# Rework of the lead-in to the expert visits: first token-tile modulation moved wholly to ScalarE, with gate rows, weight splits and table warm-up reordered

A Trainium2 kernel in raw Bass, reviewed for correctness before it was run.

## The reference

~~~python
import jax, jax.numpy as jnp
from jax import lax
import numpy as np
D_MODEL = 1024
BATCH = 1
SEQ = 256
DEPTH = 2
N_MIXERS = 3
Q_BLOCK = 128
ROPE_THETA = 500000.0
EPS = 1e-6
MAX_POS_OFFSET = 4096
SB_HEADS = 8
SB_HEAD_DIM = D_MODEL // SB_HEADS
MLA_HEADS = 8
MLA_Q_LORA = 256
MLA_KV_LORA = 128
MLA_NOPE_DIM = 128
MLA_ROPE_DIM = 64
MLA_V_DIM = D_MODEL // MLA_HEADS
DSA_HEADS = 8
DSA_KV_HEADS = 2
DSA_HEAD_DIM = 128
DSA_ROT_DIM = DSA_HEAD_DIM // 4
IDX_HEADS = 8
IDX_DIM = 64
IDX_ROT_DIM = IDX_DIM // 4
DSA_TOPK_MAX = 256
DSA_IN_WIDTH = (DSA_HEADS * DSA_HEAD_DIM + 2 * DSA_KV_HEADS * DSA_HEAD_DIM
                + IDX_HEADS * IDX_DIM + IDX_DIM + IDX_HEADS)
D_FF = 2816
N_EXPERTS = 8
TOP_K = 2
D_FF_EXPERT = 1408
kernel_name = 'hybrid_sb_mla_dsa_moe_adaln'
def _n_layers_of(period, phase):
    return len(range(phase, DEPTH, period))
def _rmsnorm(x, g):
    xf = x.astype(jnp.float32)
    y = xf * lax.rsqrt(jnp.mean(xf * xf, axis=-1, keepdims=True) + EPS)
    return (y * g.astype(jnp.float32)).astype(x.dtype)
def _rope_tables(positions, rot_dim):
    inv_freq = ROPE_THETA ** (-jnp.arange(0, rot_dim, 2, dtype=jnp.float32) / rot_dim)
    ang = positions.astype(jnp.float32)[..., None] * inv_freq
    return jnp.cos(ang), jnp.sin(ang)
def _apply_rope(x, cos, sin):
    rot = 2 * cos.shape[-1]
    if x.ndim == 4:
        cos, sin = cos[:, :, None, :], sin[:, :, None, :]
    xr = x[..., :rot].astype(jnp.float32)
    x1, x2 = xr[..., :rot // 2], xr[..., rot // 2:]
    xr = jnp.concatenate([x1 * cos - x2 * sin, x2 * cos + x1 * sin], axis=-1).astype(x.dtype)
    return jnp.concatenate([xr, x[..., rot:]], axis=-1)
def _swiglu(h, w_gu, w_down):
    a, b = jnp.split(h @ w_gu, 2, axis=-1)
    return (jax.nn.silu(a) * b) @ w_down
def _stick_breaking(h, w_in, w_out):
    B, S, _ = h.shape
    q, k, v = jnp.split((h @ w_in).reshape(B, S, 3 * SB_HEADS, SB_HEAD_DIM), 3, axis=2)
    scale = SB_HEAD_DIM ** -0.5
    outs = []
    for start in range(0, S, Q_BLOCK):
        end = start + Q_BLOCK
        z = jnp.einsum('bqhd,bkhd->bhqk', q[:, start:end], k[:, :end]).astype(jnp.float32) * scale
        mask = jnp.arange(end)[None, :] < jnp.arange(start, end)[:, None]
        log_beta = jax.nn.log_sigmoid(z)
        log_fail = jnp.where(mask, jax.nn.log_sigmoid(-z), 0.0)
        tail = lax.cumsum(log_fail, axis=3, reverse=True) - log_fail
        a = jnp.where(mask, jnp.exp(log_beta + tail), 0.0)
        outs.append(jnp.einsum('bhqk,bkhd->bqhd', a.astype(v.dtype), v[:, :end]))
    o = jnp.concatenate(outs, axis=1).reshape(B, S, SB_HEADS * SB_HEAD_DIM)
    return o @ w_out
def _causal_softmax_attention(q, k, v, scale):
    S = q.shape[1]
    outs = []
    for start in range(0, S, Q_BLOCK):
        end = start + Q_BLOCK
        s = jnp.einsum('bqhd,bkhd->bhqk', q[:, start:end], k[:, :end]).astype(jnp.float32) * scale
        mask = jnp.arange(end)[None, :] <= jnp.arange(start, end)[:, None]
        p = jax.nn.softmax(jnp.where(mask, s, -jnp.inf), axis=-1)
        outs.append(jnp.einsum('bhqk,bkhd->bqhd', p.astype(v.dtype), v[:, :end]))
    return jnp.concatenate(outs, axis=1)
def _mla(h, cos, sin, w_in, g_q, w_q_up, g_kv, w_kv_up, w_out):
    B, S, _ = h.shape
    c_q, c_kv, k_rope = jnp.split(h @ w_in, [MLA_Q_LORA, MLA_Q_LORA + MLA_KV_LORA], axis=-1)
    q = (_rmsnorm(c_q, g_q) @ w_q_up).reshape(B, S, MLA_HEADS, MLA_NOPE_DIM + MLA_ROPE_DIM)
    q_nope, q_rope = jnp.split(q, [MLA_NOPE_DIM], axis=-1)
    kv = (_rmsnorm(c_kv, g_kv) @ w_kv_up).reshape(B, S, MLA_HEADS, MLA_NOPE_DIM + MLA_V_DIM)
    k_nope, v = jnp.split(kv, [MLA_NOPE_DIM], axis=-1)
    q_rope = _apply_rope(q_rope, cos, sin)
    k_rope = _apply_rope(k_rope, cos, sin)
    q = jnp.concatenate([q_nope, q_rope], axis=-1)
    k = jnp.concatenate([k_nope, jnp.broadcast_to(k_rope[:, :, None, :], (B, S, MLA_HEADS, MLA_ROPE_DIM))], axis=-1)
    o = _causal_softmax_attention(q, k, v, (MLA_NOPE_DIM + MLA_ROPE_DIM) ** -0.5)
    return o.reshape(B, S, MLA_HEADS * MLA_V_DIM) @ w_out
def _dsa(h, cos_a, sin_a, cos_i, sin_i, w_in, g_kidx, w_out):
    B, S, _ = h.shape
    widths = [DSA_HEADS * DSA_HEAD_DIM, DSA_KV_HEADS * DSA_HEAD_DIM, DSA_KV_HEADS * DSA_HEAD_DIM,
              IDX_HEADS * IDX_DIM, IDX_DIM]
    cuts = [int(i) for i in np.cumsum(widths)]
    q, k, v, q_idx, k_idx, w_idx = jnp.split(h @ w_in, cuts, axis=-1)
    q = _apply_rope(q.reshape(B, S, DSA_HEADS, DSA_HEAD_DIM), cos_a, sin_a)
    k = _apply_rope(k.reshape(B, S, DSA_KV_HEADS, DSA_HEAD_DIM), cos_a, sin_a)
    v = v.reshape(B, S, DSA_KV_HEADS, DSA_HEAD_DIM)
    q_idx = _apply_rope(q_idx.reshape(B, S, IDX_HEADS, IDX_DIM), cos_i, sin_i)
    k_idx = _apply_rope(_rmsnorm(k_idx, g_kidx), cos_i, sin_i)
    w_idx = w_idx.astype(jnp.float32) * (IDX_HEADS ** -0.5)
    n_sel = min(DSA_TOPK_MAX, S // 4)
    group = DSA_HEADS // DSA_KV_HEADS
    gather = jax.vmap(lambda t, i: t[i])
    outs = []
    for start in range(0, S, Q_BLOCK):
        end = start + Q_BLOCK
        n_keys = min(S, max(end, n_sel))
        q_pos = jnp.arange(start, end)
        logits = jnp.einsum('bqhd,bkd->bqhk', q_idx[:, start:end], k_idx[:, :n_keys]).astype(jnp.float32) * IDX_DIM ** -0.5
        score = jnp.einsum('bqhk,bqh->bqk', jax.nn.relu(logits), w_idx[:, start:end])
        score = jnp.where(jnp.arange(n_keys)[None, None, :] <= q_pos[None, :, None], score, -jnp.inf)
        _, sel = lax.top_k(score, n_sel)
        valid = sel <= q_pos[None, :, None]
        k_sel = gather(k, sel)
        v_sel = gather(v, sel)
        qg = q[:, start:end].reshape(B, Q_BLOCK, DSA_KV_HEADS, group, DSA_HEAD_DIM)
        s = jnp.einsum('bqgnd,bqkgd->bqgnk', qg, k_sel).astype(jnp.float32) * DSA_HEAD_DIM ** -0.5
        p = jax.nn.softmax(jnp.where(valid[:, :, None, None, :], s, -jnp.inf), axis=-1)
        o = jnp.einsum('bqgnk,bqkgd->bqgnd', p.astype(v.dtype), v_sel)
        outs.append(o.reshape(B, Q_BLOCK, DSA_HEADS * DSA_HEAD_DIM))
    return jnp.concatenate(outs, axis=1) @ w_out
def _moe(h, w_router, b_router, w_gu, w_down):
    logits = (h @ w_router).astype(jnp.float32) + b_router.astype(jnp.float32)
    top_vals, top_idx = lax.top_k(logits, TOP_K)
    top_w = jax.nn.softmax(top_vals, axis=-1)
    gates = jnp.sum(jax.nn.one_hot(top_idx, N_EXPERTS, dtype=jnp.float32) * top_w[..., None], axis=-2)
    out = jnp.zeros_like(h)
    for e in range(N_EXPERTS):
        out = out + gates[..., e:e + 1].astype(h.dtype) * _swiglu(h, w_gu[e], w_down[e])
    return out
def setup_inputs(seed: int = 0) -> dict:
    key = jax.random.key(seed)
    keys = iter(jax.random.split(key, 40))
    def nrm(shape, scale):
        return jax.random.normal(next(keys), shape, jnp.float32) * scale
    def gain(shape):
        return 1.0 + nrm(shape, 0.02)
    d = D_MODEL
    n_a, n_b, n_c = _n_layers_of(N_MIXERS, 0), _n_layers_of(N_MIXERS, 1), _n_layers_of(N_MIXERS, 2)
    n_dense, n_moe = _n_layers_of(2, 0), _n_layers_of(2, 1)
    x = nrm((BATCH, SEQ, d), 1.0)
    c = nrm((BATCH, d), 1.0)
    offset = jax.random.randint(next(keys), (BATCH, 1), 0, MAX_POS_OFFSET, dtype=jnp.int32)
    positions = offset + jnp.arange(SEQ, dtype=jnp.int32)[None, :]
    return {
        'x': x,
        'c': c,
        'positions': positions,
        'ada_w': nrm((DEPTH, d, 6 * d), 0.5 * d ** -0.5),
        'ada_b': nrm((DEPTH, 6 * d), 0.02),
        'norm_g': gain((DEPTH, 4, d)),
        'sb_w_in': nrm((n_a, d, 3 * SB_HEADS * SB_HEAD_DIM), d ** -0.5),
        'sb_w_out': nrm((n_a, SB_HEADS * SB_HEAD_DIM, d), (SB_HEADS * SB_HEAD_DIM) ** -0.5),
        'mla_w_in': nrm((n_b, d, MLA_Q_LORA + MLA_KV_LORA + MLA_ROPE_DIM), d ** -0.5),
        'mla_g_q': gain((n_b, MLA_Q_LORA)),
        'mla_w_q_up': nrm((n_b, MLA_Q_LORA, MLA_HEADS * (MLA_NOPE_DIM + MLA_ROPE_DIM)), MLA_Q_LORA ** -0.5),
        'mla_g_kv': gain((n_b, MLA_KV_LORA)),
        'mla_w_kv_up': nrm((n_b, MLA_KV_LORA, MLA_HEADS * (MLA_NOPE_DIM + MLA_V_DIM)), MLA_KV_LORA ** -0.5),
        'mla_w_out': nrm((n_b, MLA_HEADS * MLA_V_DIM, d), (MLA_HEADS * MLA_V_DIM) ** -0.5),
        'dsa_w_in': nrm((n_c, d, DSA_IN_WIDTH), d ** -0.5),
        'dsa_g_kidx': gain((n_c, IDX_DIM)),
        'dsa_w_out': nrm((n_c, DSA_HEADS * DSA_HEAD_DIM, d), (DSA_HEADS * DSA_HEAD_DIM) ** -0.5),
        'ffn_w_gu': nrm((n_dense, d, 2 * D_FF), d ** -0.5),
        'ffn_w_down': nrm((n_dense, D_FF, d), D_FF ** -0.5),
        'moe_w_router': nrm((n_moe, d, N_EXPERTS), d ** -0.5),
        'moe_b_router': nrm((n_moe, N_EXPERTS), 0.01),
        'moe_w_gu': nrm((n_moe, N_EXPERTS, d, 2 * D_FF_EXPERT), d ** -0.5),
        'moe_w_down': nrm((n_moe, N_EXPERTS, D_FF_EXPERT, d), D_FF_EXPERT ** -0.5),
    }
def reference(x, c, positions, ada_w, ada_b, norm_g, sb_w_in, sb_w_out, mla_w_in, mla_g_q,
              mla_w_q_up, mla_g_kv, mla_w_kv_up, mla_w_out, dsa_w_in, dsa_g_kidx, dsa_w_out,
              ffn_w_gu, ffn_w_down, moe_w_router, moe_b_router, moe_w_gu, moe_w_down):
    cond = jax.nn.silu(c)
    cos_m, sin_m = _rope_tables(positions, MLA_ROPE_DIM)
    cos_a, sin_a = _rope_tables(positions, DSA_ROT_DIM)
    cos_i, sin_i = _rope_tables(positions, IDX_ROT_DIM)
    counters = [0, 0, 0]
    for layer in range(DEPTH):
        mod = (cond @ ada_w[layer] + ada_b[layer])[:, None, :]
        sh_m, sc_m, g_m, sh_f, sc_f, g_f = jnp.split(mod, 6, axis=-1)
        gn = norm_g[layer]
        h = _rmsnorm(x, gn[0]) * (1.0 + sc_m) + sh_m
        kind = layer % N_MIXERS
        j = counters[kind]
        counters[kind] += 1
        if kind == 0:
            y = _stick_breaking(h, sb_w_in[j], sb_w_out[j])
        elif kind == 1:
            y = _mla(h, cos_m, sin_m, mla_w_in[j], mla_g_q[j], mla_w_q_up[j], mla_g_kv[j],
                     mla_w_kv_up[j], mla_w_out[j])
        else:
            y = _dsa(h, cos_a, sin_a, cos_i, sin_i, dsa_w_in[j], dsa_g_kidx[j], dsa_w_out[j])
        x = x + g_m * _rmsnorm(y, gn[1])
        h = _rmsnorm(x, gn[2]) * (1.0 + sc_f) + sh_f
        f = layer // 2
        if layer % 2 == 0:
            y = _swiglu(h, ffn_w_gu[f], ffn_w_down[f])
        else:
            y = _moe(h, moe_w_router[f], moe_b_router[f], moe_w_gu[f], moe_w_down[f])
        x = x + g_f * _rmsnorm(y, gn[3])
    return x
_drawn_inputs = setup_inputs
def setup_inputs(seed=0):
    import zlib
    import numpy as np
    out = dict(_drawn_inputs(seed))
    spreads = {}
    factors = {'mla_g_q': 5.632, 'mla_g_kv': 3.383, 'moe_b_router': 3.139}
    for name, (base, spread) in spreads.items():
        noise = np.random.default_rng([zlib.crc32(name.encode()), seed]).standard_normal(out[name].shape)
        drawn = base * np.exp(spread * noise) if base else spread * noise
        out[name] = __import__('jax').numpy.asarray(drawn.astype(out[name].dtype))
    for name, factor in factors.items():
        out[name] = (out[name] * factor).astype(out[name].dtype)
    return out
~~~

## The kernel before

This version passed the check below.

Parts that the change does not touch are left out, as marked.

~~~python
from contextlib import ExitStack
import concourse.bass as bass
from concourse import mybir
F32 = mybir.dt.float32
F32R = mybir.dt.float32r
I32 = mybir.dt.int32
ALU = mybir.AluOpType
ACT = mybir.ActivationFunctionType
AX = mybir.AxisListType
P = 128
T = 256
TC = T // P
D = 1024
DC = D // P
EPS = 1e-6
SB_H = 8
FF = 2816
FG = FF // 256
FC = FF // P
MLA_H = 8
QL, KVL, NOPE, ROPE = 256, 128, 128, 64
HR = ROPE // 2
MLA_IN = QL + KVL + ROPE
QW = NOPE + ROPE
KVW = 2 * P
E = 8
EF = 1408
EFC = EF // P
EW = (4, 4, 3)
EG = len(EW)
ED = (EFC + 1) // 2
VISITS = 2 * E
LW = 96
CAP = P
R = 6
PIECE = 2048
FAR = 2.0 ** 100
MAGIC = 12582912.0
TWO_PI = 6.283185307179586
PI_A, PI_B = 6.28125, 0.0019350051879882812
PI_C = TWO_PI - PI_A - PI_B
PI_MAX = 3.1415925
QKV_ORDER = ((0, 0), (1, 0), (2, 0), (0, 1), (1, 1), (2, 1), (3, 0), (3, 1), (4, 0), (4, 1), (5, 0), (5, 1))
QK_DONE = tuple(QKV_ORDER.index((g, 1)) + 1 for g in range(4))
COND_ROW = 20
NROWS = 21
def trunk(nc, x_d, c_d, pos_d, ada_w, ada_b, norm_g, sb_w_in, sb_w_out, mla_w_in, mla_g_q, mla_w_q_up,
# ... lines 48 to 99 left out
    NG = 4 * EG
    NK = NG + ED
# ... lines 102 to 119 left out
    with ctx:
# ... lines 121 to 149 left out
        cond = sb("cond", [P, DC])
        shift = sb("shift", [P, 4, DC])
        scale = sb("scale", [P, 4, DC])
        ssq = sb("ssq", [P, 8, TC])
        rstd = sb("rstd", [P, 8, TC])
# ... lines 155 to 234 left out
        ysb = sb("ysb", [P, D], at=base + 4096)
        xe32 = sb("xe32", [P, DC, P], at=base + 8192)
        xe_hi = sb("xe_hi", [P, DC, P], F32R, at=base + 12288)
        xe_lo = sb("xe_lo", [P, DC, P], F32R, at=base + 16384)
# ... lines 239 to 253 left out
        NB = 3
        m_hi = w_hi + [sb("m_hi2", [P, PIECE], F32R, at=acc_at + 8192)]
        m_lo = w_lo + [sb("m_lo2", [P, PIECE], F32R, at=acc_at + 16384)]
        x_rows = nc.dram_tensor("x_rows", [(VISITS + 1) * P, D], F32, kind="Internal").ap()
        y_rows = nc.dram_tensor("y_rows", [(VISITS + 1) * P, D], F32, kind="Internal").ap()
        assert base + 45056 <= nc.sbuf_usable_end, (base, nc.sbuf_usable_end)
        ps = ctx.enter_context(nc.psum_tensor("ps", [P, 8, 512], F32))
        def sem(name):
            return ctx.enter_context(nc.semaphore(name))
# ... lines 263 to 277 left out
        mod_mm, mod_ok = sem("mod_mm"), sem("mod_ok")
        gate_mm, gate_ok, bias_in = sem("gate_mm"), sem("gate_ok"), sem("bias_in")
        s_gain = [sem(f"s_gain{w}") for w in range(2)]
        ss_done, root_done, eps_ok = sem("ss_done"), sem("root_done"), sem("eps_ok")
# ... lines 282 to 284 left out
        tr_done = sem("tr_done")
        t_done, t_act, hThi, hTlo = sem("t_done"), sem("t_act"), sem("hThi"), sem("hTlo")
        kr_read, qr_read, e_x01, macc_a = sem("kr_read"), sem("qr_read"), sem("e_x01"), sem("macc_a")
        ev_qkv, v_c0 = sem("ev_qkv"), sem("v_c0")
        z_mm, ln_ok, sp_ok, sphi, splo = sem("z_mm"), sem("ln_ok"), sem("sp_ok"), sem("sphi"), sem("splo")
        tail_mm, a_ok, pv_mm, ev_v, unseen_ok = (sem("tail_mm"), sem("a_ok"), sem("pv_mm"), sem("ev_v"),
                                                 sem("unseen_ok"))
        oT_hi, oT_lo = sem("oT_hi"), sem("oT_lo")
        sil_ok, hid_ok = sem("sil_ok"), sem("hid_ok")
        gThi, gTlo = sem("gThi"), sem("gTlo")
        trig_a, trig_ok = sem("trig_a"), sem("trig_ok")
        trig_mm, trigT_ok = sem("trig_mm"), sem("trigT_ok")
        lat_q, cT_ok, cThi, cTlo, sq_ok = sem("lat_q"), sem("cT_ok"), sem("cThi"), sem("cTlo"), sem("sq_ok")
        kt_ok, swr_ok = sem("kt_ok"), sem("swr_ok")
        sum_mm, root_kv_ok, qs_ok = sem("sum_mm"), sem("root_kv_ok"), sem("qs_ok")
        kra_ok, kr_mm, kr_ok = sem("kra_ok"), sem("kr_mm"), sem("kr_ok")
        qr_up, qra_ok, qr_mm, qr_ok = sem("qr_up"), sem("qra_ok"), sem("qr_mm"), sem("qr_ok")
        q_up_mm, qT_ok, k_up_mm, kT_a, kT_d = sem("q_up_mm"), sem("qT_ok"), sem("k_up_mm"), sem("kT_a"), sem("kT_d")
        v_mm, v_a, v_d, pad_ok = sem("v_mm"), sem("v_a"), sem("v_d"), sem("pad_ok")
        s_mm, smax_ok, exp_ok, prob_ok, pT_mm, pT_d, pT_a = (sem("s_mm"), sem("smax_ok"), sem("exp_ok"), sem("prob_ok"),
                                                             sem("pT_mm"), sem("pT_d"), sem("pT_a"))
        xr_mm, xr_a, xr_d, bias_mm, bias_ok, mod_r = (sem("xr_mm"), sem("xr_a"), sem("xr_d"), sem("bias_mm"),
                                                      sem("bias_ok"), sem("mod_r"))
        lg_mm, wt_a, wt_ok, member_ok, pos_mm, visit_ok = (sem("lg_mm"), sem("wt_a"), sem("wt_ok"),
                                                           sem("member_ok"), sem("pos_mm"), sem("visit_ok"))
        row_ok, s_rows_x, s_xe, comb_ok = sem("row_ok"), sem("s_rows_x"), sem("s_xe"), sem("comb_ok")
        s_blank = sem("s_blank")
        sel0_ok = sem("sel0_ok")
        sel_ok, sel_mm, selT_ok = sem("sel_ok"), sem("sel_mm"), sem("selT_ok")
        ylhi, yllo, yl_mm = sem("ylhi"), sem("yllo"), sem("yl_mm")
        s_y, s_ylast, s_yof = sem("s_y"), sem("s_ylast"), sem("s_yof")
        dve_step, act_step = sem("dve_step"), sem("act_step")
        e_xT, e_t, e_t1, e_xhi, e_xlo = sem("e_xT"), sem("e_t"), sem("e_t1"), sem("e_xhi"), sem("e_xlo")
        e_sil, e_hid, e_hidT, e_ghi, e_glo = (sem("e_sil"), sem("e_hid"), sem("e_hidT"), sem("e_ghi"),
                                              sem("e_glo"))
        e_y = sem("e_y")
        filled, total = [], [0] * R
        for n in range(N0 + NK):
            total[n % R] += 16
            filled.append(total[n % R])
        before_visits = [max([filled[n] for n in range(r, N0, R)]) for r in range(R)]
        per_visit = [total[r] - before_visits[r] for r in range(R)]
        mod_no = {part: n + 1 for n, part in enumerate(((0, 0), (0, 1), (0, 2), (0, 3), (1, 0), (1, 1), (3, 0), (2, 0), (2, 1), (3, 1)))}
        t_before = (0, 4, 7)
        h_before = (0, 8, 14)
        def wait_piece(eng, n):
            eng.wait_ge(landed[n % R], filled[n])
        def wait_expert_piece(eng, i, k):
            v, k = divmod(k, NK)
            n = N0 + k
            eng.wait_ge(landed[n % R], filled[n] + per_visit[n % R] * v + per_visit[n % R] * i)
        def slot(n, shape):
            return ring[n % R][:, 0:piece_elems(shape)]
        def load(eng, n, src, shape):
            eng.dma_start(slot(n, shape), src).then_inc(landed[n % R], 16)
        def paired_piece(n, third, q):
            if third == 2:
                seg = 4 + q // 4
                return ring[n % R][:, :].rearrange("p (k n) -> p k n", k=2), acc[:, seg * D:(seg + 1) * D]
            half = slice(512 * (q // 4), 512 * (q // 4) + 512)
            return (ring[n % R][:, :].rearrange("p (k s n) -> p k s n", k=2, s=2),
                    acc[:, 0:2 * D].rearrange("p (s n) -> p s n", s=2)[:, :, half])
        def chain(eng, step_sem):
            count = [0]
            def link(ins):
# ... lines 350 to 387 left out
        def _(pool):
# ... lines 389 to 442 left out
            with pool.Fori(0, last) as i:
                pool.wait_ge(e_y, i + 1)
                pool.dma_start(y_rows.rearrange("(v p) n -> v p n", p=P)[i], ysb[:, :]).then_inc(s_y, 16)
                pool.wait_ge(s_y, 16 * i + 16)
                pool.wait_ge(e_xT, 2 * i + 2)
                pool.dma_start(xe_in[:, :], x_rows.rearrange("(v p) n -> v p n", p=P)[i + 1]).then_inc(s_xe, 16)
            pool.wait_ge(e_y, last + 1)
# ... lines 450 to 462 left out
        def _(act):
# ... lines 464 to 484 left out
            def root(u, c, width=D):
                act.wait_ge(ss_done, TC * u + c + 1)
                act.activation(rstd[:, u, c:c + 1], ssq[:, u, c:c + 1], ACT.Sqrt, scale=1.0 / width,
                               bias=eps[:, 0:1]).then_inc(root_done, 1)
            def branch_squares(u, q, b0, m, out=junk, halves=range(TC)):
                for c in range(TC):
# ... lines 491 to 500 left out
            def early_squares(i, q, b0, m, out):
# ... lines 502 to 508 left out
                act.wait_ge(sqa_done, 2 * i + TC)
                act.activation(base_a[:, i, :], ssq_a[:, i, :], ACT.Identity, scale=1.0 / D, bias=eps[:, 0:1])\
                    .then_inc(base_ok, 1)
            def late_squares(i, q, b0, m, out):
                act.wait_ge(base_ok, i + 1)
                for c in range(TC):
# ... lines 515 to 521 left out
                    act.wait_ge(ss_done, TC * q + c + 1)
                    act.activation(rstd[:, q, c:c + 1], ssq[:, q, c:c + 1], ACT.Sqrt, scale=1.0 / D,
                                   bias=base_a[:, i, c:c + 1]).then_inc(root_done, 1)
            def new_squares(u, i, out, halves=range(TC)):
                act.wait_ge(sqa_done, 2 * i + TC)
# ... lines 527 to 531 left out
            warmed = [0]
            def warm(func):
                act.activation(warm_out[:, warmed[0]:warmed[0] + 1], ones[0:1, 0:1], func)
                warmed[0] += 1
# ... lines 536 to 540 left out
            def modulated_hi(v, b0=0, first_half=True, second_half=True):
                def modulate(k):
# ... lines 543 to 547 left out
                    else:
                        act.wait_ge(mod_ok, mod_no[v, 1])
                        rows_T = ps[:, b0 + k // 2, (k % 2) * T:(k % 2 + 1) * T]
                    return act.activation(t32[:, k, :], rows_T, ACT.Identity,
                                          scale=scale[:, v, k:k + 1], bias=shift[:, v, k:k + 1])
                def upper(k0, k1):
                    act.activation(hT_hi[:, k0:k1, :], t32[:, k0:k1, :], ACT.Copy).then_inc(hThi, 1)
# ... lines 555 to 587 left out
            act.wait_ge(consts, 1)
            warm(ACT.Silu)
            act.wait_ge(cols_ok, 1)
            act.activation(cond[:, :], cols[:, :, COND_ROW], ACT.Silu).then_inc(cond_ok, 1)
            warm(ACT.Sqrt)
            act.wait_ge(s_x, 16)
            for c in range(TC):
# ... lines 595 to 598 left out
            for c in range(TC):
                act.wait_ge(rstd_done, c + 1)
                act.activation(xhat[:, c, :], x[:, c, :], ACT.Copy, scale=rstd[:, 0, c:c + 1]).then_inc(xhat_done, 1)
            act.dma_start(wr[:, :, :], w_router[0].rearrange("(k p) n -> p k n", p=P)).then_inc(s_small, 16)
            act.dma_start(br[:, :], b_router).then_inc(s_small, 16)
# ... lines 604 to 614 left out
            def stick_fail(g):
                act.wait_ge(z_mm, g + 1)
                link(act.activation(flat(g), scored(g), ACT.Abs))
                link(act.activation(flat(g), flat(g), ACT.Exp, scale=-1.0))
            def stick_log(g):
                act.activation(flat(g), flat(g), ACT.Ln, bias=1.0).then_inc(ln_ok, 1)
            def stick_upper(g):
                act.wait_ge(z_mm, 2)
# ... lines 623 to 629 left out
            for g in range(4):
# ... lines 631 to 634 left out
                for b in range(2):
                    act.activation(qkT[:, h + 2 * b:h + 2 * b + 2, s * T:(s + 1) * T],
                                   ps[:, 2 * g + b, :].rearrange("p (a t) -> p a t", a=2), ACT.Copy,
                                   scale=(float(P) ** -0.5 if s == 0 else 1.0)).then_inc(ev_qkv, 1)
                if g == 2:
                    act.wait_ge(trig_a, 1)
# ... lines 641 to 654 left out
            M = first["sb_out"]
# ... lines 656 to 661 left out
            hi(M + 4)
            warm(ACT.Sqrt)
            early_squares(0, 1, 4, M + 3, junk)
            late_squares(0, 1, 4, M + 3, junk)
# ... lines 666 to 668 left out
            M = first["gu"]
# ... lines 670 to 672 left out
            for j in range(FG):
# ... lines 674 to 678 left out
                if j >= 2:
                    act.wait_ge(gTlo, j - 1)
                act.activation(hid[j % 2][:, :, :], ps[:, 2 * (j % 2), :].rearrange("p (a t) -> p a t", a=2), ACT.Silu)\
                    .then_inc(sil_ok, 1)
            M = first["down"]
# ... lines 684 to 687 left out
            hi(M + FG)
            warm(ACT.Sqrt)
            branch_squares(4, 3, 4, M + FG - 1)
            M = first["mla_in"]
# ... lines 692 to 707 left out
            act.wait_ge(sum_mm, 1)
            act.activation(root_kv[:, :], ps[:, 0, 0:T], ACT.Sqrt, scale=1.0 / KVL, bias=eps[:, 0:1]).then_inc(root_kv_ok, 1)
            act.activation(qs[:, :], ps[:, 0, T:T + TC], ACT.Sqrt, scale=float(QW) / QL, bias=eps[:, 1:2]).then_inc(qs_ok, 1)
            hi(M + 4)
            act.wait_ge(cT_ok, 2)
# ... lines 713 to 730 left out
            M = first["mla_out"]
            warm(ACT.Exp)
            hi(M + 1)
            def exps(u):
                act.wait_ge(smax_ok, u + 1)
                for h in (2 * u, 2 * u + 1):
                    g, a = divmod(h, 4)
                    act.activation(prob[g][:, a, 0, :], ps[:, h, 0:P], ACT.Exp, scale=qs[:, 0:1],
                                   bias=nmax[:, g, 0, a:a + 1], accum_out=psum_p[:, g, 0, a:a + 1]).then_inc(exp_ok, 1)
                    act.activation(prob[g][:, a, 1:3, :], ps[:, h, P:3 * P].rearrange("p (b n) -> p b n", b=2), ACT.Exp,
                                   scale=qs[:, 1:2], bias=nmax[:, g, 1, a:a + 1],
                                   accum_out=psum_p[:, g, 1, a:a + 1]).then_inc(exp_ok, 1)
            def turned(u):
                act.wait_ge(pT_mm, u + 1)
                g, a = divmod(2 * u, 4)
                act.activation(prob[g][:, a:a + 2, :, :].rearrange("p h b n -> p h (b n)"),
                               ps[:, 2 * u:2 * u + 2, 0:3 * P], ACT.Copy).then_inc(pT_a, 1)
            def pair_hi(u):
                act.wait_ge(pv_mm, 2 + u + 1)
                act.activation(hT_hi[:, 2 * u:2 * u + 2, :], ps[:, 2 * u:2 * u + 2, 0:T], ACT.Copy).then_inc(oT_hi, 1)
            for u in range(4):
                exps(u)
            pair_hi(0)
            turned(2)
            pair_hi(1)
            turned(3)
            pair_hi(2)
            pair_hi(3)
            hi(M + 2)
            hi(M + 3)
            warm(ACT.Sqrt)
            def x_turned(c):
                act.wait_ge(xr_mm, 2 * c + 1)
                act.activation(xT32[:, c, 0:4, :].rearrange("p k n -> p (k n)"), ps[:, 2 * c, :], ACT.Copy)\
                    .then_inc(xr_a, 1)
            def ehi(i, k, uses=None):
                wait_expert_piece(act, i, k)
                act.wait_ge(used, M0 + max(k - NB + 1, 0) + NK * i if uses is None else uses)
                n_c = piece_elems(expert_piece(0, k % NK)[1])
                act.activation(m_hi[k % NB][:, 0:n_c], ring[(N0 + k) % R][:, 0:n_c], ACT.Copy).then_inc(hi_done, 1)
            early_squares(1, 5, 0, M + 3, mjunk)
            ehi(0, 0, M + 3)
            late_squares(1, 5, 0, M + 3, mjunk)
            new_squares(6, 1, mjunk, (0,))
            x_turned(0)
            x_turned(1)
            new_squares(6, 1, mjunk, (1,))
            for c in range(TC):
                act.wait_ge(rstd_done, TC * 6 + c + 1)
                act.activation(xhat[:, c, :], x[:, c, :], ACT.Copy, scale=rstd[:, 6, c:c + 1]).then_inc(xhat_done, 1)
            ehi(0, 1)
            warm(ACT.Exp)
            act.wait_ge(lg_mm, 1)
            act.wait_ge(wt_a, 1)
            act.activation(wt[:, 1, :], diff[:, :], ACT.Exp).then_inc(wt_ok, 1)
            warm(ACT.Silu)
            act.wait_ge(gate_mm, 4)
            ehi(0, 2)
            def x_first(b):
                act.wait_ge(e_x01, b + 1)
                for a in range(2):
                    k = 4 * b + a
                    ins = act.activation(xe32[:, k, :], ps[:, 1 + 2 * b, a * P:(a + 1) * P], ACT.Identity,
                                         scale=scale[:, 3, k:k + 1], bias=shift[:, 3, k:k + 1])
                ins.then_inc(e_t, 1)
                act.wait_ge(e_t, b + 1)
                act.wait_ge(e_t1, b + 1)
                act.activation(xe_hi[:, 4 * b:4 * b + 4, :], xe32[:, 4 * b:4 * b + 4, :], ACT.Copy).then_inc(e_xhi, 1)
            def x_half(n, b):
                act.wait_ge(e_xT, n + b + 1)
                for a in range(4):
                    k = 4 * b + a
                    ins = act.activation(xe32[:, k, :], ps[:, 1 + 2 * b, a * P:(a + 1) * P], ACT.Identity,
                                         scale=scale[:, 3, k:k + 1], bias=shift[:, 3, k:k + 1])
                ins.then_inc(e_t, 1)
                act.wait_ge(e_t, n + b + 1)
                act.activation(xe_hi[:, 4 * b:4 * b + 4, :], xe32[:, 4 * b:4 * b + 4, :], ACT.Copy).then_inc(e_xhi, 1)
            def y_out(n):
                act.wait_ge(used, n)
                act.activation(ysb[:, :].rearrange("p (a b) -> p a b", a=2), ps[:, 6:8, :], ACT.Copy).then_inc(e_y, 1)
            x_first(0)
            x_first(1)
            act.wait_ge(visit_ok, 1)
            last = act.value_load(n_last[0:1, 0:1], min_val=E - 1, max_val=2 * E - 1)
            def visit_hi(i, more):
                def sil(j):
                    act.wait_ge(used, M0 + 4 * j + 4 + NK * i)
                    if j >= 2:
                        act.wait_ge(e_hid, EG * i + j - 1)
                    act.activation(esil[j % 2][:, 0:gw[j]], ps[:, 2 * j, 0:gw[j]], ACT.Silu).then_inc(e_sil, 1)
                def eg_hi(j):
                    act.wait_ge(e_hidT, EG * i + j + 1)
                    act.activation(eT_hi[:, f0[j]:f0[j] + EW[j], :].rearrange("p a b -> p (a b)"),
                                   ps[:, 2 * j, 0:gw[j]], ACT.Copy).then_inc(e_ghi, 1)
                y_out(M0 + NK * i)
                for j in range(EG):
                    ehi(i, 4 * j + 3)
                    if j >= 1:
                        eg_hi(j - 1)
                    ehi(i, 4 * j + 4)
                    ehi(i, 4 * j + 5)
                    sil(j)
                    ehi(i, 4 * j + 6)
                if more:
                    x_half(2 * i + 2, 0)
                else:
                    act.wait_ge(sel_mm, 1)
                    act.activation(selT[:, :], ps[:, 1, 0:T], ACT.Copy).then_inc(selT_ok, 1)
                ehi(i, NG + 3)
                eg_hi(EG - 1)
                if more:
                    x_half(2 * i + 2, 1)
                ehi(i, NG + 4)
                ehi(i, NG + 5)
                if more:
                    for k in range(NB):
                        ehi(i, NK + k)
            with act.Fori(0, last) as i:
                visit_hi(i, True)
            visit_hi(last, False)
            act.wait_ge(s_yof, 64)
            for c in range(TC):
                act.activation(macc[:, c, :], y_of[:, 0, c, :], ACT.Copy, scale=wt[:, 0, c:c + 1]).then_inc(macc_a, 1)
            for a in range(2):
                if a == 0:
# ... lines 856 to 858 left out
                act.activation(yl_hi[:, a * 512:(a + 1) * 512], ps[:, 6 + a, :], ACT.Copy).then_inc(ylhi, 1)
            warm(ACT.Sqrt)
            for c in range(TC):
                act.wait_ge(comb_ok, c + 1)
# ... lines 863 to 871 left out
        def _(dve):
# ... lines 873 to 930 left out
            def modulated(v, b0=0, first_half=True, second_half=True):
                def modulate(k):
# ... lines 933 to 936 left out
                    else:
                        rows_T = ps[:, b0 + k // 2, (k % 2) * T:(k % 2 + 1) * T]
                    return dve.tensor_scalar(t32[:, k, :], rows_T, scale[:, v, k:k + 1], shift[:, v, k:k + 1], ALU.mult,
                                             ALU.add)
                def lower(n, k0, k1):
# ... lines 942 to 959 left out
            def mod_shift(v, b, at=0):
                l, w = divmod(v, 2)
                dve.wait_ge(mod_mm, mod_no[v, 0])
                dve.tensor_tensor(shift[:, v, :], ps[:, b, at:at + DC], cols[:, :, bias_row(l, 3 * w)], ALU.add)\
                    .then_inc(mod_ok, 1)
            def mod_scale(v, b, at=0):
                l, w = divmod(v, 2)
                dve.wait_ge(mod_mm, mod_no[v, 1])
                link(dve.tensor_tensor(scale[:, v, :], ps[:, b, at + DC:at + 2 * DC], cols[:, :, bias_row(l, 3 * w + 1)],
                                       ALU.add))
                dve.scalar_tensor_tensor(scale[:, v, :], scale[:, v, :], 1.0, cols[:, :, 12 + 4 * l + 2 * w],
                                         ALU.add, ALU.mult).then_inc(mod_ok, 1)
                dve.wait_ge(mod_ok, mod_no[v, 1])
            def mod_cols(v, b):
                dve.wait_ge(mod_mm, mod_no[v, 1])
                mod_shift(v, b)
                mod_scale(v, b)
            def gate_rows(n, b0):
                l, w = gates[n]
                dve.wait_ge(s_gain[w], 16 * (l + 1))
                dve.wait_ge(gate_mm, n + 1)
                g = gate[w][:, :].rearrange("p (a b) -> p a b", a=2)
                dve.tensor_tensor(g, ps[:, b0:b0 + 2, :], g, ALU.mult).then_inc(gate_ok, 1)
# ... lines 983 to 1028 left out
            def mod_half(a, sums):
                part = slice(4 * a, 4 * a + 4)
                dve.wait_ge(mod_mm, mod_no[0, 2 * a + 1])
                dve.tensor_tensor(shift[:, 0, part], sums[0], cols[:, part, bias_row(0, 0)], ALU.add).then_inc(mod_ok, 1)
                link(dve.tensor_tensor(scale[:, 0, part], sums[1], cols[:, part, bias_row(0, 1)], ALU.add))
                dve.scalar_tensor_tensor(scale[:, 0, part], scale[:, 0, part], 1.0, cols[:, part, 12], ALU.add, ALU.mult)\
                    .then_inc(mod_ok, 1)
                dve.wait_ge(mod_ok, mod_no[0, 2 * a + 1])
# ... lines 1037 to 1118 left out
            M = first["sb_out"]
# ... lines 1120 to 1128 left out
            lo(M + 3)
            gate_rows(0, 0)
            lo(M + 4)
            gated_residual(0, 0, 1, 4, 0)
# ... lines 1133 to 1136 left out
            M = first["gu"]
# ... lines 1138 to 1141 left out
            for j in range(FG):
# ... lines 1143 to 1151 left out
                if j == 5:
                    gate_rows(1, 4)
                ada(1)
            M = first["down"]
# ... lines 1156 to 1164 left out
            M = first["mla_in"]
# ... lines 1166 to 1170 left out
            lo(M + 1)
            gate_rows(2, 2)
            lo(M + 2)
            dve.wait_ge(lat_q, 1)
# ... lines 1175 to 1218 left out
            M = first["mla_out"]
# ... lines 1220 to 1226 left out
            dve.wait_ge(s_small, 32)
            link(dve.tensor_tensor(shift_wr[:, :, :], wr[:, :, :], shift[:, 3, :].unsqueeze(2).broadcast_to([P, DC, E]),
                                   ALU.mult))
            dve.tensor_reduce(swr[:, :], shift_wr[:, :, :].rearrange("p k e -> p e k"), AX.X, ALU.add).then_inc(swr_ok, 1)
# ... lines 1231 to 1267 left out
            for u in range(4):
                pair_lo(u)
                if u == 0:
                    mod_scale(3, 1, 480)
                    dve.tensor_tensor(wr_mod[:, :, :], wr[:, :, :], scale[:, 3, :].unsqueeze(2).broadcast_to([P, DC, E]),
                                      ALU.mult).then_inc(mod_r, 1)
            lo(M + 2)
            lo(M + 3)
            def x_turned(c):
                dve.wait_ge(xr_mm, 2 * c + 2)
                dve.tensor_copy(xT32[:, c, 4:8, :].rearrange("p k n -> p (k n)"), ps[:, 2 * c + 1, :]).then_inc(xr_d, 1)
            gated_residual(1, 2, 5, 0, 0)
            x_turned(0)
            x_turned(1)
            dve.tensor_copy(lg_add[:, :], ps[:, 7, 0:E]).then_inc(bias_ok, 1)
            def elo(i, k):
                dve.wait_ge(hi_done, M0 + k + 1 + NK * i)
                n_c = piece_elems(expert_piece(0, k % NK)[1])
                dve.tensor_tensor(m_lo[k % NB][:, 0:n_c], ring[(N0 + k) % R][:, 0:n_c],
                                  m_hi[k % NB][:, 0:n_c].bitcast(F32), ALU.subtract).then_inc(freed, 1)
            elo(0, 0)
            for c in range(TC):
                rms(6, c)
# ... lines 1291 to 1303 left out
            link(dve.tensor_tensor(level[:, :, :, :], level[:, :, :, :],
                                   earlier[:, :, :].unsqueeze(1).broadcast_to([P, TC, E, E]), ALU.mult))
            link(dve.tensor_tensor(above[:, :, :, :], above[:, :, :, :], level[:, :, :, :], ALU.max))
            link(dve.tensor_reduce(rank[:, :, :], above[:, :, :, :], AX.X, ALU.add))
            dve.tensor_scalar(member[:, :, :], rank[:, :, :], 2.0, None, ALU.is_lt).then_inc(member_ok, 1)
            for r in range(2):
                ins = dve.tensor_scalar(one[:, r, :, :], rank[:, :, :], float(r), None, ALU.is_equal)
            link(ins)
            link(dve.tensor_tensor(gap[:, :, :], one[:, 1, :, :], one[:, 0, :, :], ALU.subtract))
            link(dve.tensor_tensor(gap[:, :, :], gap[:, :, :], lg[:, :, :], ALU.mult))
            dve.tensor_reduce(diff[:, :], gap[:, :, :], AX.X, ALU.add).then_inc(wt_a, 1)
            dve.wait_ge(pos_mm, 1)
            where = ps[:, 0, 256:256 + TC * E].rearrange("p (c e) -> p c e", c=TC)
            dve.tensor_scalar(over[:, :, :], where, float(CAP), float((E - 1) * CAP), ALU.is_ge, ALU.mult)
            link(dve.tensor_tensor(place[:, :, :], where, row_of[:, :].unsqueeze(1).broadcast_to([P, TC, E]), ALU.add))
            link(dve.tensor_tensor(place[:, :, :], place[:, :, :], over[:, :, :], ALU.add))
            link(dve.tensor_tensor(chosen[:, :, :, :], one[:, :, :, :],
                                   place[:, :, :].unsqueeze(1).broadcast_to([P, 2, TC, E]), ALU.mult))
            link(dve.tensor_reduce(row_f[:, :, :], chosen[:, :, :, :], AX.X, ALU.add))
            dve.wait_ge(consts, 12)
            for c in range(TC):
                ins = dve.tensor_scalar(sel0[:, c, :], slot_no[:, :], row_f[:, 0, c:c + 1], None, ALU.is_equal)
            link(ins)
            for c in range(TC):
                ins = dve.scalar_tensor_tensor(sel0[:, c, :], slot_no[:, :], row_f[:, 1, c:c + 1], sel0[:, c, :],
                                               ALU.is_equal, ALU.add).then_inc(sel0_ok, 1)
            rows_flat = row_f[:, :, :].rearrange("p r c -> p (r c)")
            dve.tensor_copy(row_in[:, :], rows_flat).then_inc(row_ok, 1)
            dve.tensor_scalar(row_out[:, :], rows_flat, float(P), None, ALU.add).then_inc(row_ok, 1)
            link(dve.tensor_reduce(count_f[:, :], ps[:, 0, 272:272 + E], AX.X, ALU.max))
            link(dve.tensor_scalar(count_f[:, :], count_f[:, :], float(CAP), float(E), ALU.is_gt, ALU.mult))
            dve.tensor_scalar(n_last[:, :], count_f[:, :], float(E - 1), None, ALU.add).then_inc(visit_ok, 1)
            gate_rows(3, 4)
            def last_weights():
                dve.wait_ge(wt_ok, 1)
                link(dve.tensor_scalar(wt[:, 0, :], wt[:, 1, :], 1.0, None, ALU.add))
                link(dve.reciprocal(wt[:, 0, :], wt[:, 0, :]))
                link(dve.tensor_tensor(wt[:, 1, :], wt[:, 1, :], wt[:, 0, :], ALU.mult))
                link(dve.tensor_tensor(in_last[:, :, :], in_last[:, :, :], wt[:, :, :], ALU.mult))
                dve.tensor_tensor(wt_last[:, :], in_last[:, 0, :], in_last[:, 1, :], ALU.add)
            def last_slots():
                link(dve.tensor_scalar(from_last[:, :], count_f[:, :], float(P), float((E - 1) * P), ALU.mult, ALU.add))
                link(dve.tensor_scalar(last_slot[:, :, :], row_f[:, :, :], from_last[:, 0:1], None, ALU.subtract))
                for c in range(TC):
                    dve.tensor_scalar(sel[:, c, :], slot_no[:, :], last_slot[:, 0, c:c + 1], None, ALU.is_equal)
                link(dve.tensor_scalar(in_last[:, :, :], last_slot[:, :, :], 0.0, None, ALU.is_ge))
            def last_places():
                for c in range(TC):
                    dve.scalar_tensor_tensor(sel[:, c, :], slot_no[:, :], last_slot[:, 1, c:c + 1], sel[:, c, :],
                                             ALU.is_equal, ALU.add).then_inc(sel_ok, 1)
            def combine(c):
                dve.wait_ge(s_yof, 64)
                dve.wait_ge(macc_a, c + 1)
                link(dve.scalar_tensor_tensor(macc[:, c, :], y_of[:, 1, c, :], wt[:, 1, c:c + 1], macc[:, c, :], ALU.mult,
                                              ALU.add))
            def x_lo(n, b):
                dve.wait_ge(e_xhi, n + b + 1)
                dve.tensor_tensor(xe_lo[:, 4 * b:4 * b + 4, :], xe32[:, 4 * b:4 * b + 4, :],
                                  xe_hi[:, 4 * b:4 * b + 4, :].bitcast(F32), ALU.subtract).then_inc(e_xlo, 1)
            def x_first(b):
                dve.wait_ge(e_xT, b + 1)
                for a in range(2):
                    k = 4 * b + 2 + a
                    ins = dve.tensor_scalar(xe32[:, k, :], ps[:, (2, 7)[b], a * P:(a + 1) * P], scale[:, 3, k:k + 1],
                                            shift[:, 3, k:k + 1], ALU.mult, ALU.add)
                ins.then_inc(e_t1, 1)
            for b in range(2):
                x_first(b)
                x_lo(0, b)
            elo(0, 1)
            elo(0, 2)
            last = dve.value_load(n_last[0:1, 0:1], min_val=E - 1, max_val=2 * E - 1)
            def visit_lo(i, more):
                def times_up(j):
                    dve.wait_ge(e_sil, EG * i + j + 1)
                    dve.tensor_tensor(ehid[j % 2][:, 0:gw[j]], esil[j % 2][:, 0:gw[j]], ps[:, 2 * j + 1, 0:gw[j]],
                                      ALU.mult).then_inc(e_hid, 1)
                def eg_lo(j):
                    dve.wait_ge(e_ghi, EG * i + j + 1)
                    out = eT_lo[:, f0[j]:f0[j] + EW[j], :].rearrange("p a b -> p (a b)")
                    hi = eT_hi[:, f0[j]:f0[j] + EW[j], :].bitcast(F32).rearrange("p a b -> p (a b)")
                    dve.tensor_tensor(out, ps[:, 2 * j, 0:gw[j]], hi, ALU.subtract).then_inc(e_glo, 1)
                for j in range(EG):
                    elo(i, 4 * j + 3)
                    if j >= 1:
                        eg_lo(j - 1)
                    elo(i, 4 * j + 4)
                    elo(i, 4 * j + 5)
                    times_up(j)
                    if not more:
                        (last_slots, last_places, last_weights)[j]()
                    elo(i, 4 * j + 6)
                if more:
                    x_lo(2 * i + 2, 0)
                elo(i, NG + 3)
                eg_lo(EG - 1)
                if more:
                    x_lo(2 * i + 2, 1)
                elo(i, NG + 4)
                elo(i, NG + 5)
                if not more:
                    for c in range(TC):
                        combine(c)
                if more:
                    for k in range(NB):
                        elo(i, NK + k)
            with dve.Fori(0, last) as i:
                visit_lo(i, True)
# ... lines 1412 to 1433 left out
        def _(pe):
# ... lines 1435 to 1507 left out
            def gate_spread(n, b0, parts=range(2)):
# ... lines 1509 to 1513 left out
                if a == 1:
                    ins.then_inc(gate_mm, 1)
            def ada_ready(l, thirds):
                pe.wait_ge(freed, ada_no[(l, thirds, DC - 1)] + 1)
# ... lines 1518 to 1623 left out
            M = first["sb_out"]
# ... lines 1625 to 1642 left out
            M = first["gu"]
# ... lines 1644 to 1650 left out
            M = first["down"]
# ... lines 1652 to 1677 left out
            M = first["mla_in"]
# ... lines 1679 to 1764 left out
            M = first["mla_out"]
# ... lines 1766 to 1839 left out
            for b in range(2):
                for a in range(4):
# ... lines 1842 to 1845 left out
                    if a == 1:
                        ins.then_inc(e_x01, 1)
                ins.then_inc(e_xT, 1)
            def turn_x(n, b):
                for a in range(4):
                    k = 4 * b + a
                    ins = pe.transpose(ps[:, 1 + 2 * b, a * P:(a + 1) * P], xe_in[:, k * P:(k + 1) * P], ident[:, :])
                ins.then_inc(e_xT, 1)
            def turn_sel():
                for c in range(TC):
# ... lines 1856 to 1860 left out
            def visit(i, more):
# ... lines 1862 to 1896 left out
                def turn(j):
# ... lines 1898 to 1901 left out
                    ins.then_inc(e_hidT, 1)
                pe.wait_ge(e_xlo, 2 * i + 1)
                for j in range(EG):
                    gate_up(4 * j)
                    gate_up(4 * j + 1)
                    if j == 0:
                        pe.wait_ge(e_xlo, 2 * i + 2)
                    if j >= 1:
                        turn(j - 1)
# ... lines 1911 to 1941 left out
def kernel(**inputs):
# ... lines 1943 to 1947 left out
    def given(name, a):
        a = np.ascontiguousarray(a)
        arrays["in_" + name] = a
        args.append(nc.dram_tensor("in_" + name, a.shape, mybir.dt.from_np(a.dtype), kind="ExternalInput").ap())
# ... lines 1952 to 1992 left out
    out = nc.dram_tensor("out", (1, T, D), F32, kind="ExternalOutput").ap()
# ... lines 1994 to 1996 left out
~~~

## The change

The lead-in to the first expert visit is shortened by letting ScalarE apply scale and shift to all eight 128-column chunks of the first selected tile. The handshake `e_t1` and VectorE's own `x_first` are then no longer needed. VectorE uses the freed time to split the second expert weight piece early, and computes the last gate rows between the two halves of the low-part subtraction. ScalarE turns the first transposed rows before the new sum of squares, and converts the third weight piece and warms the Silu table only after the tile is ready.

~~~diff
--- before.py
+++ after.py
@@ -313,9 +313,9 @@
         sel_ok, sel_mm, selT_ok = sem("sel_ok"), sem("sel_mm"), sem("selT_ok")
         ylhi, yllo, yl_mm = sem("ylhi"), sem("yllo"), sem("yl_mm")
         s_y, s_ylast, s_yof = sem("s_y"), sem("s_ylast"), sem("s_yof")
         dve_step, act_step = sem("dve_step"), sem("act_step")
-        e_xT, e_t, e_t1, e_xhi, e_xlo = sem("e_xT"), sem("e_t"), sem("e_t1"), sem("e_xhi"), sem("e_xlo")
+        e_xT, e_t, e_xhi, e_xlo = sem("e_xT"), sem("e_t"), sem("e_xhi"), sem("e_xlo")
         e_sil, e_hid, e_hidT, e_ghi, e_glo = (sem("e_sil"), sem("e_hid"), sem("e_hidT"), sem("e_ghi"),
                                               sem("e_glo"))
         e_y = sem("e_y")
         filled, total = [], [0] * R
@@ -770,10 +770,10 @@
                 act.activation(m_hi[k % NB][:, 0:n_c], ring[(N0 + k) % R][:, 0:n_c], ACT.Copy).then_inc(hi_done, 1)
             early_squares(1, 5, 0, M + 3, mjunk)
             ehi(0, 0, M + 3)
             late_squares(1, 5, 0, M + 3, mjunk)
+            x_turned(0)
             new_squares(6, 1, mjunk, (0,))
-            x_turned(0)
             x_turned(1)
             new_squares(6, 1, mjunk, (1,))
             for c in range(TC):
                 act.wait_ge(rstd_done, TC * 6 + c + 1)
@@ -782,20 +782,19 @@
             warm(ACT.Exp)
             act.wait_ge(lg_mm, 1)
             act.wait_ge(wt_a, 1)
             act.activation(wt[:, 1, :], diff[:, :], ACT.Exp).then_inc(wt_ok, 1)
-            warm(ACT.Silu)
-            act.wait_ge(gate_mm, 4)
-            ehi(0, 2)
             def x_first(b):
-                act.wait_ge(e_x01, b + 1)
-                for a in range(2):
+                for a in range(4):
+                    if a == 0:
+                        act.wait_ge(e_x01, b + 1)
+                    if a == 2:
+                        act.wait_ge(e_xT, b + 1)
                     k = 4 * b + a
-                    ins = act.activation(xe32[:, k, :], ps[:, 1 + 2 * b, a * P:(a + 1) * P], ACT.Identity,
-                                         scale=scale[:, 3, k:k + 1], bias=shift[:, 3, k:k + 1])
+                    ins = act.activation(xe32[:, k, :], ps[:, (1, 2, 3, 7)[2 * b + a // 2], (a % 2) * P:(a % 2 + 1) * P],
+                                         ACT.Identity, scale=scale[:, 3, k:k + 1], bias=shift[:, 3, k:k + 1])
                 ins.then_inc(e_t, 1)
                 act.wait_ge(e_t, b + 1)
-                act.wait_ge(e_t1, b + 1)
                 act.activation(xe_hi[:, 4 * b:4 * b + 4, :], xe32[:, 4 * b:4 * b + 4, :], ACT.Copy).then_inc(e_xhi, 1)
             def x_half(n, b):
                 act.wait_ge(e_xT, n + b + 1)
                 for a in range(4):
@@ -809,8 +808,11 @@
                 act.wait_ge(used, n)
                 act.activation(ysb[:, :].rearrange("p (a b) -> p a b", a=2), ps[:, 6:8, :], ACT.Copy).then_inc(e_y, 1)
             x_first(0)
             x_first(1)
+            act.wait_ge(gate_mm, 4)
+            ehi(0, 2)
+            warm(ACT.Silu)
             act.wait_ge(visit_ok, 1)
             last = act.value_load(n_last[0:1, 0:1], min_val=E - 1, max_val=2 * E - 1)
             def visit_hi(i, more):
                 def sil(j):
@@ -1332,9 +1334,9 @@
             dve.tensor_scalar(row_out[:, :], rows_flat, float(P), None, ALU.add).then_inc(row_ok, 1)
             link(dve.tensor_reduce(count_f[:, :], ps[:, 0, 272:272 + E], AX.X, ALU.max))
             link(dve.tensor_scalar(count_f[:, :], count_f[:, :], float(CAP), float(E), ALU.is_gt, ALU.mult))
             dve.tensor_scalar(n_last[:, :], count_f[:, :], float(E - 1), None, ALU.add).then_inc(visit_ok, 1)
-            gate_rows(3, 4)
+            elo(0, 1)
             def last_weights():
                 dve.wait_ge(wt_ok, 1)
                 link(dve.tensor_scalar(wt[:, 0, :], wt[:, 1, :], 1.0, None, ALU.add))
                 link(dve.reciprocal(wt[:, 0, :], wt[:, 0, :]))
@@ -1359,19 +1361,11 @@
             def x_lo(n, b):
                 dve.wait_ge(e_xhi, n + b + 1)
                 dve.tensor_tensor(xe_lo[:, 4 * b:4 * b + 4, :], xe32[:, 4 * b:4 * b + 4, :],
                                   xe_hi[:, 4 * b:4 * b + 4, :].bitcast(F32), ALU.subtract).then_inc(e_xlo, 1)
-            def x_first(b):
-                dve.wait_ge(e_xT, b + 1)
-                for a in range(2):
-                    k = 4 * b + 2 + a
-                    ins = dve.tensor_scalar(xe32[:, k, :], ps[:, (2, 7)[b], a * P:(a + 1) * P], scale[:, 3, k:k + 1],
-                                            shift[:, 3, k:k + 1], ALU.mult, ALU.add)
-                ins.then_inc(e_t1, 1)
-            for b in range(2):
-                x_first(b)
-                x_lo(0, b)
-            elo(0, 1)
+            x_lo(0, 0)
+            gate_rows(3, 4)
+            x_lo(0, 1)
             elo(0, 2)
             last = dve.value_load(n_last[0:1, 0:1], min_val=E - 1, max_val=2 * E - 1)
             def visit_lo(i, more):
                 def times_up(j):
~~~

## The check

The check is the build for the chip, then a run in the instruction-level simulator with its race detector on. The run must end, and the outputs must be finite and agree with the reference within bounds. The ways it can end:

A. it passes
B. a data race: two accesses to the same memory (SBUF, PSUM or DRAM) that nothing orders, a PSUM bank conflict among them
C. a semaphore race: a wait that different increments can meet, or an increment or clear that is not ordered with a wait and can change what the wait sees
D. deadlock or hang: instructions wait on each other for ever, whether the build finds the cycle, the simulator stops, or the run times out
E. NaN or inf turns up in an output or on the way
F. wrong values: finite, but they differ from the reference by more than the check allows
G. a read of memory that was never written or still holds another tile's data, or an access out of bounds
H. the build refuses the kernel: no space, an operand or instruction that the hardware rules do not allow, or a check of the builder such as low-precision accumulation
I. the chip stops the program with an error

## The review, before the run

**PSUM banks of `x_first`.** The old code read banks 1 and 3 on ScalarE and `(2, 7)[b]` on VectorE. The new index `(1, 2, 3, 7)[2 * b + a // 2]` with columns `(a % 2) * P` gives banks 1, 1, 2, 2 for b=0 and 3, 3, 7, 7 for b=1. This is the same map. Chunks 0 and 1 wait for `e_x01`, and chunks 2 and 3 wait for `e_xT`. Safe.

**`xe32` to `xe_hi` to `xe_lo`.** All four writes are now on ScalarE. The last increments `e_t`, and ScalarE waits `e_t >= b + 1` before the copy. VectorE waits for `e_xhi`. `e_t` still ends at 2, so `x_half(2i+2, b)` waiting for 2i+3+b stays right. No shown line still uses `e_t1`.

**Banks 4 and 5.** `gate_rows(3, 4)` now follows `x_lo(0, 0)`. PE starts on `e_xlo >= 1`, but `gate_up(0)` and `gate_up(1)` belong to j=0, banks 0 and 1. PE then waits `e_xlo >= 2`, which VectorE gives after the gate rows. Banks 4 and 5 (j=2) come later. Safe.

**Banks 0 and 7.** VectorE's reads of the places and counts in bank 0 precede `x_lo(0, 0)` in its queue. Bank 7 is read by `x_first(1)` before `y_out` on the same engine.

**Weight slots.** `m_hi[2]` and `m_lo[2]` lie over `acc`. `ehi(0, 2)` still follows `gate_mm >= 4`, and `elo(0, 2)` follows `hi_done`. `elo(0, 1)` uses slot 1, outside `acc`, and `ehi(0, 1)` was issued before ScalarE's wait for `lg_mm`. The order of `freed` and `hi_done` increments is unchanged.

**Deadlock.** VectorE waits for `e_xhi` 1 before `gate_ok` 4. That blocks only if PE waits for `gate_ok` 4 before the first selection. The selection uses banks 1, 2, 3 and 7, so it has no cause to. `x_turned(0)` before `new_squares` needs only PE's transposes, as `x_turned(1)` already did.

**`n_last` on VectorE: least trust.** VectorE writes it with `dve.tensor_scalar(n_last[:, :], ...).then_inc(visit_ok, 1)`. It later reads it with `last = dve.value_load(n_last[0:1, 0:1], ...)`. ScalarE waits for `visit_ok` before its own load; VectorE has no such wait.

The old order came by a detour. VectorE's `x_first`, queued after the `n_last` write, incremented `e_t1`. ScalarE waited for `e_t1` before `e_xhi`, and VectorE waited for `e_xhi` in `x_lo`. That round trip proved the write had finished.

The change cuts this chain. VectorE's waits after the write are now:
- `hi_done >= M0 + 2`, from `ehi(0, 1)`, issued earlier.
- `e_xhi` 1 and 2, which go back through `e_x01`/`e_xT` to PE. PE's selection presumably depends on `sel0_ok`, which is incremented before `n_last` is written.
- `s_gain[1]` and `gate_mm` 4, which need nothing VectorE does after `n_last`.
- `hi_done >= M0 + 3`, from `ehi(0, 2)`, which ScalarE now runs before `act.wait_ge(visit_ok, 1)`.

None descends from completion of the `n_last` write. There is no `link` after it either. The Trainium skill, page "VectorE: DVE Perf Modes", says the pipeline flush does not make a same-engine read after write safe, and that a semaphore is wanted. The kernel follows this elsewhere, for example `dve.wait_ge(mod_ok, mod_no[v, 1])` at the end of `mod_scale`.

The likely result is a reported race on `n_last`, even though the simulated value would probably be right. The doubt is whether the detector checks a register load against its own engine's writes, or whether a hidden PE line waits for `visit_ok` before the selection. A `dve.wait_ge(visit_ok, 1)` before the load would restore the order.

**Numerics.** The same fp32 multiply-add moves to another engine; no visible error is expected.

Chances: A 0.34, B 0.54, C 0.02, D 0.05, E 0.01, F 0.01, G 0.01, H 0.02, I 0.00.

Forecast: B

## The result

The version failed with a data race.

~~~text
RaceCondition: Single-core race (core 0)
READ(n_last_119) without proper synchronization with prior op WRITE(n_last_119) which is DVE instruction #348, but this READ is only synchronized with DVE instructions through #347.
Prior Instruction I-2457 : DVE TensorScalarPtr wait:S[dve_step]>=39 out=[dt.int32@n_last_119_set:[[1, 128], [1, 1]]] in=[dt.float32@count_f_113_set:[[1, 128], [1, 1]], 7] op0=AluOpType.add reverse0=False op1=AluOpType.bypass reverse1=False apply_transpose=False is_tensor_scalar_addr=False is_scalar_tensor_tensor=False is_tensor_tensor_scan=False negate_second_output=False  update:S[visit_ok]++1
Current Instruction I-2470 : DVE TensorLoad out=[R[DVE_tmp_load_n_last_119_2469]] in=[dt.int32@n_last_119_set:[[1, 1], [1, 1]]] 
~~~

## The repair

A later version passed the same check. Against the failing version:

~~~diff
--- before.py
+++ after.py
@@ -1360,18 +1360,19 @@
                                               ALU.add))
             def x_lo(n, b):
                 dve.wait_ge(e_xhi, n + b + 1)
                 dve.tensor_tensor(xe_lo[:, 4 * b:4 * b + 4, :], xe32[:, 4 * b:4 * b + 4, :],
                                   xe_hi[:, 4 * b:4 * b + 4, :].bitcast(F32), ALU.subtract).then_inc(e_xlo, 1)
             x_lo(0, 0)
             gate_rows(3, 4)
             x_lo(0, 1)
             elo(0, 2)
+            dve.wait_ge(visit_ok, 1)
             last = dve.value_load(n_last[0:1, 0:1], min_val=E - 1, max_val=2 * E - 1)
             def visit_lo(i, more):
                 def times_up(j):
                     dve.wait_ge(e_sil, EG * i + j + 1)
                     dve.tensor_tensor(ehid[j % 2][:, 0:gw[j]], esil[j % 2][:, 0:gw[j]], ps[:, 2 * j + 1, 0:gw[j]],
                                       ALU.mult).then_inc(e_hid, 1)
                 def eg_lo(j):
                     dve.wait_ge(e_ghi, EG * i + j + 1)
                     out = eT_lo[:, f0[j]:f0[j] + EW[j], :].rearrange("p a b -> p (a b)")
~~~

## Why

**The two accesses.** VectorE writes the trip count with `dve.tensor_scalar(n_last[:, :], count_f[:, :], float(E - 1), None, ALU.add).then_inc(visit_ok, 1)`. Further down the same queue it reads it into a register with `last = dve.value_load(n_last[0:1, 0:1], min_val=E - 1, max_val=2 * E - 1)`. The tool names this pair: I-2457, a `TensorScalarPtr` that does `update:S[visit_ok]++1`, and I-2470, a `TensorLoad` from `n_last`.

Both are on one engine, but program order does not count as synchronisation. VectorE has to wait for something that follows from completion of the write.

**What ordered them before.** The removed VectorE `x_first` stood after the write and ended in `ins.then_inc(e_t1, 1)`. ScalarE ran `act.wait_ge(e_t1, b + 1)` before the copy that increments `e_xhi`. VectorE then ran `dve.wait_ge(e_xhi, n + b + 1)` in `x_lo`. An instruction later than the write had therefore completed before VectorE passed `x_lo(0, 0)`, and the load came after that. The order was a by-product of a handshake meant for `xe32`.

**What the change cut.** ScalarE now writes all four chunks of each half, and `e_t1` is gone. VectorE's waits between the write and the load are these:
- `hi_done >= M0 + 2` in `elo(0, 1)`.
- `e_xhi` 1 and 2 in the two `x_lo` calls. ScalarE raises these after `e_x01`, `e_xT` and its own `e_t`.
- `s_gain` and `gate_mm >= 4` in `gate_rows(3, 4)`.
- `hi_done >= M0 + 3` in `elo(0, 2)`. ScalarE runs `ehi(0, 2)` before its own `act.wait_ge(visit_ok, 1)`, so this gets nothing from the write through that wait either.

None of the shown lines leads back to completion of the write, and the message agrees: the read "is only synchronized with DVE instructions through #347", and the write is #348. The write itself carries `wait:S[dve_step]>=39`. The line before it is a `link` on `count_f`, so #347 is probably that instruction. This is an inference, since the body of `link` is left out. On that reading, every wait after the write added no newer knowledge of VectorE's own progress.

**The repair.** It is one line, `dve.wait_ge(visit_ok, 1)`, directly before the load. The only increment of `visit_ok` in the printed code is on the writing instruction, so a value of 1 means that this write has completed. This is a real cure: it orders the read behind the producer itself, rather than hiding the pair from the checker. It cannot block for ever, because the write stands before it in the same queue and, by the shown lines, depends on nothing after it. ScalarE already waited in the same way before its own load.

The repair keeps the rest of the change: the move of `x_turned(0)`, the later `ehi(0, 2)` and Silu warm-up, the earlier `elo(0, 1)` and the later `gate_rows(3, 4)`. These pass with the wait in place, so none of them needed mending. Removing the `e_t1` round trip is what exposed the missing wait.

**What stays open.** Many of the PE lines that lead up to the visits are left out. That no path runs through them is known from the tool's message, not from reading. No run shows whether the failing version's loaded value would have been wrong.

## On a chip

Harm is possible but not shown. The Trainium skill ("VectorE: DVE Perf Modes") says that consecutive VectorE instructions without a semaphore can read stale data, but it also says that one intervening VectorE operation removed the effect, and several stand between this write and this load; no page measures a register load. By the code, a stale `n_last` could give VectorE a different `Fori` trip count from ScalarE, which could hang the visits or spoil the result.

## The review in hindsight

The review forecast B and named the right pair. The deciding step was to ask which of VectorE's waits "descends from completion of the `n_last` write", and to list them all after seeing that `e_t1` had carried the order "by a detour". The contrast with ScalarE's own `visit_ok` wait pointed the same way, and its suggested line is the one the repair adds.

It left 0.34 on a pass because the detector's view of a register load, and the left-out PE lines, were unknown.

One small flaw lies elsewhere. "Bank 7 is read by `x_first(1)` before `y_out` on the same engine" compares two reads. The hazard to close there is a PE write into bank 7 while `x_first(1)` still reads it. The shown chain from `x_first(1)` to `e_xhi` 2, then `e_xlo` 2 and `pe.wait_ge(e_xlo, 2 * i + 2)`, is what bears on it.

## What to carry to other kernels

When a change removes a handshake between engines, list everything the handshake ordered, including values it was never meant to protect. Look above all for a value that an engine writes and later reads itself. For each such pair, find a wait on that engine that follows from completion of the write, or an explicit drain of that engine between the two; queue position is not enough, and waits on other engines' unrelated work add nothing. A register load of a trip count should stand behind a wait that follows from completion of the producing instruction, most simply one on the semaphore that it increments, on every engine that loads it; this holds for the producer too, where an explicit drain between the two also serves.
